# A change to a kernel

A Trainium2 kernel in Tile. Each change is traced through the code before it is run; then its result is given, and at the end why.

## The inputs

From the reference program:

~~~python
D_MODEL = 1024
BATCH = 1
SEQ = 2048
DEPTH = 1
CHUNK = 64
N_MIXERS = 2
CONV_WIDTH = 3
N_HEADS = 16
HEAD_DIM = D_MODEL // N_HEADS
LEFT_CHUNKS = 8
BAND = (LEFT_CHUNKS + 1) * CHUNK
MAX_REL_DIST = 256
N_REL = 2 * MAX_REL_DIST + 1
D_FF = (((8 * D_MODEL + 2) // 3 + 255) // 256) * 256
N_CONV_LAYERS = (DEPTH + N_MIXERS - 1) // N_MIXERS
N_ATTN_LAYERS = DEPTH // N_MIXERS
N_ADA = 6
RMS_EPS = 1e-6
NEG_INF = -1e30
kernel_name = "hybrid_conv_chunkattn_sandwich_adaln"
_drawn_inputs = setup_inputs
def setup_inputs(seed: int = 0) -> dict:
    key = jax.random.key(seed)
    ks = jax.random.split(key, 14)
    f32 = jnp.float32
    sd = D_MODEL ** -0.5
    x = jax.random.normal(ks[0], (BATCH, SEQ, D_MODEL), f32)
    c = jax.random.normal(ks[1], (BATCH, D_MODEL), f32)
    ada_w = jax.random.normal(ks[2], (DEPTH, D_MODEL, N_ADA * D_MODEL), f32) * (0.5 * sd)
    ada_b = jax.random.normal(ks[3], (DEPTH, N_ADA * D_MODEL), f32) * 0.02
    norm_gains = 1.0 + 0.02 * jax.random.normal(ks[4], (DEPTH, 4, D_MODEL), f32)
    conv_w_in = jax.random.normal(ks[5], (N_CONV_LAYERS, D_MODEL, 3 * D_MODEL), f32) * sd
    conv_w = jax.random.normal(ks[6], (N_CONV_LAYERS, CONV_WIDTH, D_MODEL), f32) * (CONV_WIDTH ** -0.5)
    conv_w_out = jax.random.normal(ks[7], (N_CONV_LAYERS, D_MODEL, D_MODEL), f32) * sd
    attn_w_qkv = jax.random.normal(ks[8], (N_ATTN_LAYERS, D_MODEL, 3 * D_MODEL), f32) * sd
    attn_rel_bias = jax.random.normal(ks[9], (N_ATTN_LAYERS, N_HEADS, N_REL), f32) * 0.1
    attn_w_out = jax.random.normal(ks[10], (N_ATTN_LAYERS, D_MODEL, D_MODEL), f32) * sd
    ffn_w_gate_up = jax.random.normal(ks[11], (DEPTH, D_MODEL, 2 * D_FF), f32) * sd
    ffn_w_down = jax.random.normal(ks[12], (DEPTH, D_FF, D_MODEL), f32) * (D_FF ** -0.5)
    return {"x": x, "c": c, "ada_w": ada_w, "ada_b": ada_b, "norm_gains": norm_gains,
            "conv_w_in": conv_w_in, "conv_w": conv_w, "conv_w_out": conv_w_out,
            "attn_w_qkv": attn_w_qkv, "attn_rel_bias": attn_rel_bias, "attn_w_out": attn_w_out,
            "ffn_w_gate_up": ffn_w_gate_up, "ffn_w_down": ffn_w_down}
def setup_inputs(seed=0):
    import zlib
    import numpy as np
    out = dict(_drawn_inputs(seed))
    spreads = {}
    factors = {'norm_gains': 3.769}
    for name, (base, spread) in spreads.items():
        noise = np.random.default_rng([zlib.crc32(name.encode()), seed]).standard_normal(out[name].shape)
        drawn = base * np.exp(spread * noise) if base else spread * noise
        out[name] = __import__('jax').numpy.asarray(drawn.astype(out[name].dtype))
    for name, factor in factors.items():
        out[name] = (out[name] * factor).astype(out[name].dtype)
    return out
~~~

## The kernel

This version passes the check below. Parts that the changes do not touch are left out, as marked.

~~~python
from contextlib import ExitStack
from functools import partial
import numpy as np
import concourse.bass as bass
import concourse.tile as tile
from concourse import mybir
from concourse._compat import with_exitstack
F32 = mybir.dt.float32
F32R = mybir.dt.float32r
AF = mybir.ActivationFunctionType
ALU = mybir.AluOpType
P = 128
D = 1024
T = 2048
FF = 2816
KD = D // P
NF = FF // P
FH = NF // 2
EPS = 1e-6
CH = 512
NU = 2
SUBS = ((0, 4), (4, 4), (8, 3))
LEAD = 3
WHOLE, BLOCKS, SUMS, HIGH, LOW = 5, 9, 7, 5, 4
NBIG, NWP, NRAW, NTMP, NRB = 16, 7, 13, 9, 2
VB, VG, VW, VC = 0, 48, 80, 104
FEATURES = {"P1": "A11", "P2": "A12", "P3": "S4", "P4": "A22", "P5": "S1", "P6": "S2", "P7": "S3"}
LEAD_TURN = ("P1", "P2", "P7", "P6", "P5", "P3", "P4")
STEP_TURN = ("P1", "P2", "P6", "P5", "P3", "P7", "P4")
# ... lines 30 to 44 left out
):
    nc = tc.nc
    class Engine:
        def __init__(self, engine):
            self.engine = engine
        def __getattr__(self, op):
            f = getattr(self.engine, op)
            def emit(*args, **kwargs):
                return tc.keep_in_program_order(f(*args, **kwargs))
            return emit
    V, A, PE, G, SP = map(Engine, (nc.vector, nc.scalar, nc.tensor, nc.gpsimd, nc.sync))
    const = ctx.enter_context(tc.tile_pool(name="const", bufs=1))
    sb = ctx.enter_context(tc.tile_pool(name="sb", bufs=1))
    dram = ctx.enter_context(tc.tile_pool(name="dram", bufs=1, space=bass.MemoryType.DRAM))
    ps = ctx.enter_context(tc.tile_pool(name="ps", bufs=1, space=bass.MemoryType.PSUM))
    def big(name, dt=F32):
        return sb.tile([P, 4, CH], dt, tag="big", bufs=NBIG, name=name)
    def raw(name):
        return sb.tile([P, CH], F32, tag="raw", bufs=NRAW, name=name)
    def pair(name):
        return sb.tile([P, 2, CH], F32, tag="wp", bufs=NWP, name=name)
    def tmp(name):
        return sb.tile([P, CH + 2], F32, tag="tmp", bufs=NTMP, name=name)
    def small(n, name):
        return sb.tile([P, n], F32, tag="small", bufs=16, name=name)
    def bank(name):
        return ps.tile([P, CH], F32, tag="mm", bufs=8, name=name)
    now = [0]
    waiting = []
    def later(slots, f):
        waiting.append((now[0] + slots, len(waiting), f))
    def run(gen):
        def step():
            n = next(gen, None)
            if n is not None:
                later(n, step)
        step()
    def due():
        while True:
            ready = [w for w in waiting if w[0] <= now[0]]
            if not ready:
                return
            for w in sorted(ready, key=lambda w: w[:2]):
                waiting.remove(w)
                w[2]()
    def spare_bank():
        s = slots[min(int(now[0]), len(slots) - 1)]
        return s.ph.kind in ("in", "gu") or s.op not in ("P1", "P2")
    vt = const.tile([P, 112], F32, name="vt")
    SP.dma_start(vt, vec)
    ident = const.tile([P, P], F32, name="ident")
    SP.dma_start(ident, eye)
    one = const.tile([P, P], F32, name="one")
    V.memset(one, 1.0)
    mean = const.tile([P, 1], F32, name="mean")
    V.memset(mean, 1.0 / D)
    mhalf = const.tile([P, 4], F32, name="mhalf")
    V.memset(mhalf, -0.5)
    carry = const.tile([P, KD, 2], F32, name="carry")
    V.memset(carry, 0.0)
    cact = const.tile([P, KD], F32, name="cact")
    A.activation(cact, vt[:, VC : VC + KD], AF.Silu)
    V.tensor_scalar(vt[:, VG : VG + 4 * KD], vt[:, VG : VG + 4 * KD], -0.5, None, ALU.mult)
    mA = [const.tile([P, KD], F32, name=f"mA{i}") for i in range(2)]
    mB = [const.tile([P, KD], F32, name=f"mB{i}") for i in range(2)]
    mG = [const.tile([P, KD], F32, name=f"mG{i}") for i in range(2)]
    def col(t, k):
        return t[:, k : k + 1]
    def mod_fold(m, k, s):
        i, which = m // 3, m % 3
        b = col(vt, VB + m * KD + k)
        if which == 0:
            V.tensor_tensor(col(mB[i], k), s, b, ALU.add)
            return
        t = small(1, f"mf{m}_{k}")
        V.tensor_tensor(t, s, b, ALU.add)
        if which == 1:
            V.scalar_tensor_tensor(col(mA[i], k), t, 1.0, col(vt, VG + 2 * i * KD + k), ALU.add, ALU.mult)
        else:
            V.tensor_tensor(col(mG[i], k), t, col(vt, VG + (2 * i + 1) * KD + k), ALU.mult)
    def columns(row, r, n=4):
        A.copy(r[0:1, : n * P], row[0:1, : n * P])
        for c in range(n):
            PE.transpose(row[:, c : c + 1], r[0:1, c * P : (c + 1) * P], ident[0:1, 0:1])
    def mods_later(ms):
        for m in ms:
            for q in range(4):
                acc = sb.tile([P, 2 * P], F32, tag="acc", bufs=1, name=f"acc{m}_{q}")
                t = None
                for h in range(5):
                    last, t = t, None
                    if h < 4:
                        t = raw(f"ada{m}_{q}_{h}")
                        SP.dma_start(t, ada[((m - 2) * 4 + q) * 4 + h])
                    if last is not None:
                        for i in range(2):
                            weigh(acc, last[:, i * 256 : i * 256 + 256], 2 * h - 2 + i)
                    yield 2
                yield 1
                while not spare_bank():
                    yield 1
                pt = bank(f"pm{m}_{q}")
                for c in range(2):
                    PE.matmul(pt[:, c : c + 1], acc[:, c * P : (c + 1) * P], one[:, 0:1], start=True, stop=True)
                yield 0.5
                for c in range(2):
                    mod_fold(m, 2 * q + c, pt[:, c : c + 1])
    def weigh(acc, w, k):
        if k == 0:
            V.tensor_scalar(acc, w, col(cact, k), None, ALU.mult)
        else:
            V.scalar_tensor_tensor(acc, w, col(cact, k), acc, ALU.mult, ALU.add)
    def root(v, name):
        p, t = small(4, name + "p"), small(4, name + "t")
        G.tensor_tensor(p, v, mhalf, ALU.pow)
        yield 1
        q = sb.tile([P, 4], F32, tag="q", bufs=8, name=name + "q")
        V.tensor_tensor(t, p, p, ALU.mult)
        V.tensor_tensor(t, t, v, ALU.mult)
        V.scalar_tensor_tensor(q, t, -3.0, p, ALU.add, ALU.mult)
        return q
    def at_once(gen):
        while True:
            try:
                next(gen)
            except StopIteration as e:
                return e.value
    def diagonal(q, name):
        dg = tmp(name + "d")
        for t in range(4):
            V.tensor_scalar(dg[:, t * P : (t + 1) * P], ident, q[:, t : t + 1], None, ALU.mult)
        return dg
    def spread(dg, name):
        ps_ = bank(name + "b")
        PE.matmul(ps_, one, dg[:, :CH], start=True, stop=True)
        rb = sb.tile([P, CH], F32, tag="rb", bufs=NRB, name=name + "r")
        A.copy(rb, ps_)
        return rb
    def spread_later(q, name, put):
        dg = diagonal(q, name)
        yield 2
        put(spread(dg, name))
    def norm_of_sums(acc, name):
        st = bank(name + "s")
        for t in range(4):
            PE.matmul(st[:, t : t + 1], acc[:, t * P : (t + 1) * P], mean, start=True, stop=True)
        v = small(4, name + "v")
        V.tensor_scalar(v, st[:, :4], EPS, None, ALU.add)
        yield 1
        return (yield from root(v, name))
    def norm_of_rows(g, name, put):
        s = [small(4, f"{name}a{i}") for i in range(2)]
        for t in range(4):
            for i in range(2):
                xr = raw(f"xr{g}{t}{i}")
                r0 = g * CH + t * P
                SP.dma_start(xr, x[r0 : r0 + P, i * CH : (i + 1) * CH])
                yield 2
                A.activation(xr, xr, AF.Square, scale=1.0 / 32.0, accum_out=s[i][:, t : t + 1])
        yield 1
        v = small(4, name + "v")
        V.tensor_tensor(v, s[0], s[1], ALU.add)
        V.tensor_scalar(v, v, EPS, None, ALU.add)
        yield 1
        q = yield from root(v, name)
        yield 1
        yield from spread_later(q, name, put)
    def scratch(shape, name):
        return dram.tile(shape, F32, name=name)
# ... lines 214 to 216 left out
    z_d = [[scratch([P, KD, CH], f"z{u}{c}") for c in range(2)] for u in range(NU)]
    x1_d = [[scratch([P, KD, CH], f"x1{u}{c}") for c in range(2)] for u in range(NU)]
    z2_d = [[scratch([P, KD, CH], f"z2{u}{c}") for c in range(2)] for u in range(NU)]
    weights = {"in": w_in, "out": w_out, "gu": w_gu, "down": w_down}
    kept = {}
    def width(kind, grp):
        return P * (SUBS[grp // 4][1] if kind == "down" else 4)
    def load_block(kind, grp, b):
        n = width(kind, grp)
        t = raw(f"{kind}{grp}b{b}")
        SP.dma_start(t[:, :n], weights[kind][grp, b][:, :n])
        return t[:, :n]
    class Blocks:
        NEEDS = {"P1": ("11",), "P2": ("21",), "P7": ("12", "22"), "P6": ("12", "22", "11+")}
        AFTER = {"P5": ("P2", "P6")}
        FROM = {"11": 0, "12": 1, "22": 2, "21": 3, "11+": 0}
        def __init__(self, kind, grp):
            self.kind, self.grp, self.b, self.split, self.summed = kind, grp, {}, {}, set()
        def load(self, op):
            for i in self.NEEDS.get(op, ()):
                if i not in self.b:
                    self.b[i] = load_block(self.kind, self.grp, self.FROM[i])
        def sum(self, op):
            b = self.b
            if op in ("P7", "P6") and "T3" not in self.summed:
                self.summed.add("T3")
                G.tensor_tensor(b["12"], b["22"], b["12"], ALU.subtract)
            if op == "P6":
                G.tensor_tensor(b["11+"], b["12"], b["11+"], ALU.add)
            if op == "P5":
                G.tensor_tensor(b["21"], b["21"], b["11+"], ALU.subtract)
                G.tensor_tensor(b["11+"], b["22"], b["11+"], ALU.subtract)
        def operand(self, op):
            return self.b[{"P1": "11", "P2": "21", "P3": "22", "P4": "21", "P5": "11+", "P6": "11+", "P7": "12"}[op]]
    class Between(Blocks):
        TURN = ("P1", "P3", "P5", "P2", "P7", "P6", "P4")
        NEEDS = {"P1": ("11",), "P3": ("22",), "P5": ("12",), "P2": ("21",)}
        AFTER = {"P5": ("P1",), "P6": ("P5",), "P4": ("P2",)}
        def sum(self, op):
            b = self.b
            if op == "P5":
                V.tensor_tensor(b["11"], b["12"], b["11"], ALU.subtract)
            elif op == "P7":
                V.tensor_tensor(b["12"], b["22"], b["12"], ALU.subtract)
            elif op == "P6":
                V.tensor_tensor(b["11"], b["22"], b["11"], ALU.subtract)
            elif op == "P4":
                V.tensor_tensor(b["21"], b["21"], b["11"], ALU.subtract)
        def operand(self, op):
            return self.b[{"P1": "11", "P3": "22", "P5": "11", "P2": "21", "P7": "12", "P6": "11", "P4": "21"}[op]]
    class Weight:
        def __init__(self, kind, grp, op, of, keep=False, ks=None):
            self.kind, self.grp, self.op, self.of, self.keep = kind, grp, op, of, keep
            self.key = (kind, grp, op)
            self.n = width(kind, grp)
            self.cols = slice(ks[0] * P, (ks[-1] + 1) * P) if ks else slice(0, self.n)
            if of:
                of.split[op] = self
        def whole(self):
            if self.of is None:
                self.w = pair(f"{self.kind}{self.grp}{self.op}k")
                n = self.cols.stop - self.cols.start
                SP.dma_start(self.w[:, :, :n], kept[self.key][:, :, self.cols])
        def blocks(self):
            if self.of:
                self.of.load(self.op)
        def sums(self):
            if self.of:
                for op in self.of.AFTER.get(self.op, ()):
                    advance("low", self.of.split[op].place)
                self.of.sum(self.op)
        def high(self):
            if self.of:
                self.t = self.of.operand(self.op)
                self.w = pair(f"{self.kind}{self.grp}{self.op}")
                A.copy(self.w[:, 0, : self.n].bitcast(F32R), self.t)
        def low(self):
            if self.of:
                w, n = self.w, self.n
                V.tensor_tensor(w[:, 1, :n].bitcast(F32R), self.t, w[:, 0, :n], ALU.subtract)
                if self.keep:
                    kept[self.key] = scratch([P, 2, CH], f"k{self.kind}{self.grp}{self.op}")
                    later(1, lambda: A.dma_start(kept[self.key][:, :, :n], w[:, :, :n]))
    class Phase:
        def __init__(self, kind, u):
            self.kind, self.u, self.name = kind, u, f"{kind}{u}"
            self.A = {}
            if kind == "in":
                self.groups = [(f, j) for j in ((0, 1, 2, 3), (1, 0, 2, 3))[u] for f in ("c", "C", "b")]
            elif kind == "gu":
                self.groups = [("g", f + FH * i) for f in range(FH) for i in range(2)]
            else:
                self.groups = [("z", i) for i in range(4)]
            self.state = [Group(self, n, *g) for n, g in enumerate(self.groups)]
    class Slot:
        def __init__(self, ph, n, op, sub=0):
            self.ph, self.n, self.op, self.sub = ph, n, op, sub
            self.g = ph.state[n]
            self.key, self.ks, subs = 0, range(4), 1
            if ph.kind == "down":
                self.key, self.ks, subs = sub, range(SUBS[sub][1]), len(SUBS)
            elif ph.kind == "out" and op in ("P1", "P2"):
                self.ks, subs = (range(3), range(3, 4))[sub], 2
            self.first, self.last = sub == 0, sub == subs - 1
            if ph.kind == "in":
                self.grp = 3 * self.g.i + n % 3
            else:
                self.grp = sub * 4 + n if ph.kind == "down" else n
    def resident(ph):
        s = [Slot(ph, n, op) for op in LEAD_TURN for n in range(LEAD)]
        for n in range(LEAD, len(ph.groups)):
            s += [Slot(ph, n, "P1"), Slot(ph, n, "P2")]
            if n > LEAD:
                s.append(Slot(ph, n - 1, "P3"))
            s += [Slot(ph, n, "P6"), Slot(ph, n, "P7")]
            if n > LEAD:
                s.append(Slot(ph, n - 1, "P4"))
            s.append(Slot(ph, n, "P5"))
        return s + [Slot(ph, n, "P3"), Slot(ph, n, "P4")]
    def lockstep(ph):
        if ph.kind == "down":
            turn = [("P1", 0), ("P1", 1), ("P2", 0), ("P2", 1), ("P1", 2), ("P2", 2)]
            turn += [(op, s) for op in STEP_TURN[2:] for s in range(len(SUBS))]
        else:
            turn = [("P1", 0), ("P2", 0), ("P1", 1), ("P2", 1)] + [(op, 0) for op in STEP_TURN[2:]]
        s = [Slot(ph, n, op, sub) for op, sub in turn for n in range(4)]
        if ph.last:
            s[-12:] = sorted(s[-12:], key=lambda x: (x.n, x.sub))
        return s
    class Group:
        def __init__(self, ph, n, what, i):
            self.ph, self.n, self.what, self.i = ph, n, what, i
            self.name = f"{ph.name}{what}{i}"
            self.done = set()
        def dst(self, c):
            if self.what == "z":
                tok, n = {"11": (0, self.i), "21": (1, self.i), "22": (1, self.i + 4)}[c]
                return self.ph.z(tok, n)
            if self.what == "g" and c != "22" and self.n != LEAD - 1:
                return self.act(c == "21")
            t = tmp(f"{self.name}_{c}")
            setattr(self, "t" + c, t)
            return t[:, 2:]
        def act(self, tok):
            k, pos = self.i % FH, 2 * (self.i // FH)
            if k not in self.ph.y:
                self.ph.y[k] = big(f"{self.ph.name}a{k}")
            return self.ph.y[k][:, pos + tok, :]
        def after(self, op):
# ... lines 366 to 382 left out
            self.done.add(op)
            if op in ("P5", "P7") and {"P5", "P7"} <= self.done:
                V.tensor_tensor(self.c22, self.pd, self.c22, ALU.add)
                self.ready("22")
        def ready(self, c):
            self.done.add(c)
            getattr(self, "ready_" + self.what)(c)
        def ready_c(self, c, lower=0):
            ph, j = self.ph, self.i + lower
            if c == "12":
# ... lines 393 to 395 left out
                self.taps(t, j, 2 * (lower // 4))
            if {"21", "22"} <= self.done and c in ("21", "22"):
                t = self.t21
                V.tensor_tensor(t[:, 2:], t[:, 2:], self.t22[:, 2:], ALU.mult)
                V.tensor_copy(t[:, 0:2], self.t11[:, CH : CH + 2])
                V.tensor_copy(carry[:, j, :], t[:, CH : CH + 2])
                self.taps(t, j, 2 * (lower // 4) + 1)
        def ready_C(self, c):
            self.ready_c(c, 4)
        def taps(self, u, j, pos):
            ph = self.ph
            if self.i not in ph.y:
                ph.y[self.i] = big(f"{ph.name}y{self.i}")
            t = ph.y[self.i][:, pos, :]
            w = lambda tap: col(vt, VW + tap * KD + j)
            def rest():
                V.scalar_tensor_tensor(t, u[:, 1 : CH + 1], w(1), t, ALU.mult, ALU.add)
                V.scalar_tensor_tensor(t, u[:, 0:CH], w(0), t, ALU.mult, ALU.add)
            later(0.5, lambda: A.activation(t, u[:, 2:], AF.Copy, scale=w(2)))
            later(1, rest)
        def ready_b(self, c):
            ph = self.ph
            if c == "12":
                both = (0, self.c11), (2, self.pa)
            elif c == "21":
                both = (1, self.c21), (3, self.c22)
            else:
                return
            t = ph.y[self.i]
            for pos, src in both:
                V.tensor_tensor(t[:, pos, :], src, t[:, pos, :], ALU.mult)
            if c == "12":
                later(1, partial(store_operands, y_d[ph.u], self.i, ("A11", t[:, 0, :]), ("A12", t[:, 2, :])))
            if {"12", "21"} <= self.done:
                run(sums(t, y_d[ph.u], self.i, f"{self.name}s"))
        def ready_g(self, c):
            if c in ("11", "21"):
                t = self.c11 if c == "11" else self.c21
                later(1, lambda: A.activation(t, t, AF.Silu))
            elif c == "12":
                V.tensor_tensor(self.act(0), self.pa, self.c11, ALU.mult)
            if c == "21":
                later(2, self.last_g)
        def last_g(self):
            ph, k = self.ph, self.i % FH
            V.tensor_tensor(self.act(1), self.c21, self.c22, ALU.mult)
            if self.i >= FH:
                later(1, partial(store_operands, act_d[ph.u], k, ("A11", ph.y[k][:, 0, :]), ("A12", ph.y[k][:, 2, :])))
                run(sums(ph.y[k], act_d[ph.u], k, f"{self.name}s"))
        def ready_z(self, c):
            ph = self.ph
            tok, n = {"11": (0, self.i), "12": (0, self.i + 4), "21": (1, self.i), "22": (1, self.i + 4)}[c]
            z = ph.z(tok, n)
            if c == "12":
                A.copy(z, self.pa)
            add_square(ph.acc, tok, z, f"{ph.name}q{tok}{n}", V if ph.last and c == "21" else G, 0.5 if ph.last else 1)
            ph.tiles_done[tok] += 1
            ph.tile_ready(tok, n, z)
            if ph.tiles_done[tok] == KD:
                ph.half_ready(tok)
    def add_square(acc, key, z, name, E=G, lag=1):
        if key not in acc:
            acc[key] = tmp(name)
            A.activation(acc[key][:, :CH], z, AF.Square)
        else:
            sq = tmp(name)
            A.activation(sq[:, :CH], z, AF.Square)
            later(lag, lambda: E.tensor_tensor(acc[key][:, :CH], acc[key][:, :CH], sq[:, :CH], ALU.add))
    def store_operands(d, k, *os):
        for o, src in os:
            SP.dma_start(d[o][:, k, :], src)
    def sums(t, d, k, name):
        s1, s2, s4 = (tmp(f"{name}{i}")[:, :CH] for i in (1, 2, 4))
        store = partial(store_operands, d, k)
        yield 1
        V.tensor_tensor(s1, t[:, 1, :], t[:, 3, :], ALU.add)
# ... lines 472 to 483 left out
    def high(t, kn, name):
        hi = big(name + "h", F32R)
        A.copy(hi[:, :kn, :], t[:, :kn, :])
        return hi
    def low(t, hi, kn, name=None):
        lo = big(name + "l", F32R) if name else t.bitcast(F32R)
        V.tensor_tensor(lo[:, :kn, :], t[:, :kn, :], hi[:, :kn, :].bitcast(F32), ALU.subtract)
        return hi, lo
    def scaled(t, i, kk, rb, k4):
        V.scalar_tensor_tensor(t[:, k4, :], t[:, k4, :], col(mA[i], kk * 4 + k4), rb, ALU.mult, ALU.mult)
    def shifted(t, i, kk, k4):
        A.activation(t[:, k4, :], t[:, k4, :], AF.Identity, bias=col(mB[i], kk * 4 + k4))
    class Features:
        def __init__(self, ph, src, rb, i):
            self.ph, self.src, self.rb, self.i, self.t, self.hi = ph, src, rb, i, {}, {}
            self.place = {"a": (0, 0), "b": (0, 1), "c": (1, 0), "d": (1, 1)}
        def load(self, *keys):
            for key in keys:
                self.t[key] = big(f"{self.ph.name}{key}")
                self.src(self.t[key], *self.place[key])
        def scale(self, key, k4s=range(4)):
            tok, kk = self.place[key]
            for k4 in k4s:
                scaled(self.t[key], self.i, kk, self.rb[tok], k4)
        def shift(self, key, k4s=range(4)):
            for k4 in k4s:
                shifted(self.t[key], self.i, self.place[key][1], k4)
        def s3(self):
            t = self.t
            t["e"] = big(f"{self.ph.name}e")
            V.tensor_tensor(t["e"], t["a"], t["c"], ALU.subtract)
        def s1(self):
            V.tensor_tensor(self.t["c"], self.t["c"], self.t["d"], ALU.add)
        def s2(self):
            V.tensor_tensor(self.t["a"], self.t["c"], self.t["a"], ALU.subtract)
        def s4(self):
            V.tensor_tensor(self.t["b"], self.t["b"], self.t["a"], ALU.subtract)
        SOURCE = {"A11": "a", "A12": "b", "S3": "e", "S2": "a", "S1": "c", "S4": "b", "A22": "d"}
        def high(self, op):
            self.hi[op] = high(self.t[self.SOURCE[op]], 4, self.ph.name + op)
        def low(self, op):
            self.ph.A[op, 0] = low(self.t[self.SOURCE[op]], self.hi[op], 4, self.ph.name + op)
    def normalized(f, at, early):
        for op, off, step in (
            ("P1", -12, partial(f.load, "a")), ("P1", -8, partial(f.scale, "a")), ("P1", -7, partial(f.shift, "a")),
            ("P1", -6, partial(f.high, "A11")), ("P1", -5, partial(f.low, "A11")),
            ("P2", -9, partial(f.load, "b")), ("P2", -6, partial(f.scale, "b")), ("P2", -5, partial(f.shift, "b")),
            ("P2", -4, partial(f.high, "A12")), ("P2", -3, partial(f.low, "A12")),
            ("P7", -11, partial(f.load, "c")), ("P7", -8, partial(f.scale, "c")), ("P7", -7, partial(f.shift, "c")),
            ("P7", -6, f.s3), ("P7", -5, partial(f.high, "S3")), ("P7", -4, partial(f.low, "S3")),
            ("P6", -12, partial(f.load, "d")), ("P6", -9, partial(f.scale, "d")), ("P6", -8, partial(f.shift, "d")),
            ("P6", -7, f.s1), ("P6", -6, f.s2), ("P6", -5, partial(f.high, "S2")), ("P6", -4, partial(f.low, "S2")),
            ("P5", -6, partial(f.high, "S1")), ("P5", -5, partial(f.low, "S1")),
            ("P3", -8, f.s4), ("P3", -6, partial(f.high, "S4")), ("P3", -5, partial(f.low, "S4")),
            ("P4", -7, partial(f.high, "A22")), ("P4", -6, partial(f.low, "A22")),
        ):
            at(op, off - early, step)
    def loaded(ph, slots, first):
        d = (y_d if ph.kind == "out" else act_d)[ph.u]
        tiles = {}
        for n, s in enumerate(slots):
            if s.n == 0:
                op = FEATURES[s.op]
                k0 = SUBS[s.key][0] if ph.kind == "down" else 0
                k = slice(s.ks[0], s.ks[-1] + 1)
                name = f"{ph.name}{op}{s.key}"
                if (op, s.key) not in tiles:
                    tiles[op, s.key] = {}
                def load(op=op, k0=k0, k=k, t=tiles[op, s.key], name=name):
                    if not t:
                        t[0] = big(name)
                    SP.dma_start(t[0][:, k, :], d[op][:, k0 + k.start : k0 + k.stop, :])
                def upper(k=k, t=tiles[op, s.key], name=name):
                    if len(t) < 2:
                        t[1] = big(name + "h", F32R)
                    A.copy(t[1][:, k, :], t[0][:, k, :])
                def lower(op=op, key=s.key, k=k, t=tiles[op, s.key]):
                    lo = t[0].bitcast(F32R)
                    V.tensor_tensor(lo[:, k, :], t[0][:, k, :], t[1][:, k, :].bitcast(F32), ALU.subtract)
                    ph.A[op, key] = t[1], lo
                late = ph.kind == "down" and s.op == "P1" and s.sub == 2 or ph.kind == "out" and s.op in ("P1", "P2") and s.sub
                schedule(first + n - (4 if late else 6), load)
                schedule(first + n - (2 if late else 4), upper)
                schedule(first + n - (1 if late else 3), lower)
    phases = [Phase(k, u) for k, u in (("in", 0), ("out", 0), ("in", 1), ("out", 1),
                                       ("gu", 0), ("down", 0), ("gu", 1), ("down", 1))]
    slots, first, own = [], {}, {}
    for ph in phases:
        ph.last = ph is phases[-1]
        own[ph.name] = s = resident(ph) if ph.kind in ("in", "gu") else lockstep(ph)
        ph.y, ph.parts, ph.acc, ph.tiles_done = {}, {}, {}, [0, 0]
        if slots and slots[-1].ph.kind in ("in", "gu"):
            first[ph.name] = len(slots) - 2
            slots[-2:] = s[:2] + slots[-2:] + s[2:]
        else:
            first[ph.name] = len(slots)
            slots += s
    events = {}
    def schedule(slot, f):
        events.setdefault(max(slot, 0), []).append(f)
    order, of = [], {}
    in_between = {"in0": [("out", g) for g in range(4)], "in1": [("gu", g) for g in range(LEAD)],
                  "gu0": [("down", g) for g in range(12)]}
    extra = {}
    for name, groups in in_between.items():
        extra[name] = [Weight(k, g, op, b, True) for k, g in groups for b in [Between(k, g)]
                       for op in Between.TURN]
    count = {}
    position = []
    for s in slots:
        ph = s.ph
        whole = ph.kind in ("out", "down") or s.n < LEAD and ph.name != "in0"
        if whole:
            w = Weight(ph.kind, s.grp, s.op, None, ks=s.ks if ph.kind == "out" else None)
        else:
            b = of.setdefault((ph.name, s.n), Blocks(ph.kind, s.grp))
            w = Weight(ph.kind, s.grp, s.op, b, ph.name == "in0" and LEAD <= s.n < 2 * LEAD)
        s.w = w
        position.append(len(order))
        order.append(w)
        if s.n >= LEAD and extra.get(ph.name):
            n = count[ph.name] = count.get(ph.name, 0) + 1
            total = 7 * (len(ph.groups) - LEAD)
            every = 7 * len(in_between[ph.name])
            while extra[ph.name] and every - len(extra[ph.name]) < n * every / (total - 6):
                order.append(extra[ph.name].pop(0))
    position += [len(order) - 1] * 16
    for i, w in enumerate(order):
        w.place = i
    steps = {"whole": [0, WHOLE], "blocks": [0, BLOCKS], "low": [0, LOW], "high": [0, HIGH], "sums": [0, SUMS]}
    BEFORE = {"low": "high", "high": "sums", "sums": "blocks"}
    def advance(step, to):
        st = steps[step]
        while st[0] <= to:
            if step in BEFORE:
                advance(BEFORE[step], st[0])
            getattr(order[st[0]], step)()
            st[0] += 1
    def supply(i):
        for step, (_, ahead) in steps.items():
            advance(step, position[i + ahead])
    rb1 = {}
    def put(d, key, rb):
        d[key] = rb
    def after_out(ph, tok):
        u = ph.u
        rb = {}
        yield 5
        q = yield from norm_of_sums(ph.acc[tok], f"n{u}{tok}")
        yield 22 + 10 * tok
        yield from spread_later(q, f"n{u}{tok}", partial(put, rb, 0))
        acc = {}
        tiles = {}
        def load(k):
            z, xt = raw(f"zz{u}{tok}{k}"), raw(f"xx{u}{tok}{k}")
            SP.dma_start(z, z_d[u][tok][:, k, :])
            SP.dma_start(xt, xt_d[u * 2 + tok, k // 4][:, (k % 4) * CH : (k % 4 + 1) * CH])
            tiles[k] = z, xt
        load(0)
        yield 2
        for k in range(KD):
            if k + 1 < KD:
                load(k + 1)
            z, xt = tiles.pop(k)
            V.scalar_tensor_tensor(z, z, col(mG[0], k), rb[0], ALU.mult, ALU.mult)
            V.tensor_tensor(xt, xt, z, ALU.add)
            later(1, partial(add_square, acc, 0, xt, f"nq{u}{tok}{k}"))
            later(2, partial(A.dma_start, x1_d[u][tok][:, k, :], xt))
            yield 2
        yield 5
        rb1[u, tok] = yield from norm_of_sums(acc[0], f"m{u}{tok}")
    def after_down(ph, tok):
        u = ph.u
        rb = {}
        if ph.last and tok:
            yield 1
            yield from last_half(ph)
            return
        yield 4
        q = yield from norm_of_sums(ph.acc[tok], f"o{u}{tok}")
        if not ph.last:
            yield 22 + 10 * tok
        yield from spread_later(q, f"o{u}{tok}", partial(put, rb, 0))
        tiles = {}
        def load(k):
            xt = raw(f"xo{u}{tok}{k}")
            SP.dma_start(xt, x1_d[u][tok][:, k, :])
            if ph.last:
                z = ph.z(tok, k)
            else:
                z = raw(f"zo{u}{tok}{k}")
                SP.dma_start(z, z2_d[u][tok][:, k, :])
            tiles[k] = z, xt
        load(0)
        yield 2
        for k in range(KD):
            if k + 1 < KD:
                load(k + 1)
            z, xt = tiles.pop(k)
            V.scalar_tensor_tensor(z, z, col(mG[1], k), rb[0], ALU.mult, ALU.mult)
            V.tensor_tensor(xt, xt, z, ALU.add)
            later(1, partial(A.dma_start, out_tile(u, tok, k), xt))
            yield 2
    def out_tile(u, tok, k):
        return out[u * 2 + tok, k // 4][:, (k % 4) * CH : (k % 4 + 1) * CH]
    POOLS = (5, 6, 7)
    def last_half(ph):
        u, tok = ph.u, 1
        st = bank("lasts")
        for t in range(4):
            PE.matmul(st[:, t : t + 1], ph.acc[tok][:, t * P : (t + 1) * P], mean, start=True, stop=True)
        v = small(4, "lastv")
        V.tensor_scalar(v, st[:, :4], EPS, None, ALU.add)
        dg = diagonal(at_once(root(v, "last")), "last")
        b = bank("lastb")
        PE.matmul(b, one, dg[:, :CH], start=True, stop=True)
        rb = sb.tile([P, CH], F32, tag="rb", bufs=NRB, name="lastr")
        A.copy(rb, b)
        mine = [k for k in range(KD) if k not in POOLS]
        for n in range(len(mine)):
            if n < len(POOLS):
                k = POOLS[n]
                z, xt = ph.z(tok, k), ph.xt[k]
                G.tensor_tensor(z, z, rb, ALU.mult)
                G.tensor_tensor(xt, xt, z, ALU.add)
            k = mine[n]
            z, xt = ph.z(tok, k), ph.xt[k]
            V.scalar_tensor_tensor(z, z, col(mG[1], k), b, ALU.mult, ALU.mult)
            V.tensor_tensor(xt, xt, z, ALU.add)
            SP.dma_start(out_tile(u, tok, k), xt)
        for k in POOLS:
            SP.dma_start(out_tile(u, tok, k), ph.xt[k])
        yield
    def before_last(ph):
        ph.xt = {}
        for k in range(KD):
            ph.xt[k] = raw(f"xl{k}")
            SP.dma_start(ph.xt[k], x1_d[ph.u][1][:, k, :])
        yield 1
        for k in POOLS:
            z = ph.z(1, k)
            A.activation(z, z, AF.Copy, scale=col(mG[1], k))
    for ph in phases:
        if ph.kind not in ("out", "down"):
            continue
        ph.zt = {}
        def z(tok, n, ph=ph):
            if (tok, n // 4) not in ph.zt:
                ph.zt[tok, n // 4] = big(f"{ph.name}z{tok}{n // 4}")
            return ph.zt[tok, n // 4][:, n % 4, :]
        def tile_ready(tok, n, zt, ph=ph):
            if not ph.last:
                d = (z_d if ph.kind == "out" else z2_d)[ph.u][tok]
                later(1, partial(SP.dma_start, d[:, n, :], zt))
        def half_ready(tok, ph=ph):
            run((after_out if ph.kind == "out" else after_down)(ph, tok))
        ph.z, ph.tile_ready, ph.half_ready = z, tile_ready, half_ready
    def from_xt(u):
        return lambda t, tok, kk: SP.dma_start(t, xt_d[u * 2 + tok, kk].rearrange("p (a b) -> p a b", a=4))
    def start():
        ph = phases[0]
        rb, mods, rows, accs = {}, {}, {}, {}
        f = Features(ph, from_xt(0), rb, 0)
        def fetch_mod(q):
            mods[q] = []
            for i in range(2):
                t = big(f"ada{q}_{i}")
                SP.dma_start(t, ada1[q * 2 + i].rearrange("p (a b) -> p a b", a=4))
                mods[q].append(t)
        def shifts(q):
            rows[q] = bank(f"pms{q}")
            for k in range(KD):
                w = mods[q][k // 4][:, k % 4, :256]
                PE.matmul(rows[q][0:1, :256], col(cact, k), w, start=k == 0, stop=k == KD - 1)
        def scales(q, ks=range(KD)):
            if ks[0] == 0:
                accs[q] = tmp(f"am{q}")[:, :256]
            for k in ks:
                weigh(accs[q], mods[q][k // 4][:, k % 4, 256:], k)
        def factors(q):
            row = rows[q]
            columns(row, mods[q][0][:, 0, :], 2)
            for c in range(2):
                PE.matmul(row[:, 2 + c : 3 + c], accs[q][:, c * P : (c + 1) * P], one[:, 0:1], start=True, stop=True)
            for c in range(2):
                mod_fold(1, 2 * q + c, row[:, 2 + c : 3 + c])
                mod_fold(0, 2 * q + c, row[:, c : c + 1])
        def squares(key, eng):
            sq = big(f"sq{key}")
            for k4 in range(4):
                t = f.t[key][:, k4, :]
                if eng is A:
                    A.activation(sq[:, k4, :], t, AF.Square)
                else:
                    V.tensor_tensor(sq[:, k4, :], t, t, ALU.mult)
            return sq
        def means(tok, sqs):
            st = bank(f"st{tok}")
            for c in range(4):
                for i, sq in enumerate(sqs):
                    for k4 in range(4):
                        PE.matmul(st[:, c : c + 1], sq[:, k4, c * P : (c + 1) * P], mean,
                                  start=i + k4 == 0, stop=i == 1 and k4 == 3)
            v = small(4, f"v{tok}")
            V.tensor_scalar(v, st[:, :4], EPS, None, ALU.add)
            return diagonal(at_once(root(v, f"r{tok}")), f"r{tok}")
        parts = {}
        def upper(op, key, k4s):
            f.scale(key, k4s)
            f.shift(key, k4s)
            if op not in parts:
                parts[op] = ph.A[op, 0] = big(f"{ph.name}{op}h", F32R), big(f"{ph.name}{op}l", F32R)
            for k4 in k4s:
                A.copy(parts[op][0][:, k4, :], f.t[key][:, k4, :])
        def lower(op, key, k4s):
            hi, lo = parts[op]
            for k4 in k4s:
                V.tensor_tensor(lo[:, k4, :], f.t[key][:, k4, :], hi[:, k4, :].bitcast(F32), ALU.subtract)
        def split(to):
            advance("high", to)
            advance("low", to)
        def part(first, ks):
            for n in range(3):
                multiply(slots[first + n], ks)
        f.load("a", "b")
        fetch_mod(0)
# ... lines 810 to 842 left out
        scales(3)
        f.scale("c")
        f.shift("c")
        factors(3)
# ... lines 847 to 850 left out
        f.low("S3")
        f.scale("d")
        f.shift("d")
        part(3, (2, 3))
# ... lines 855 to 858 left out
        f.low("S2")
        for i, step in ((7, partial(f.high, "S1")), (8, partial(f.low, "S1")), (9, f.s4), (10, partial(f.high, "S4")),
                        (11, partial(f.low, "S4")), (12, partial(f.high, "A22")), (13, partial(f.low, "A22"))):
            schedule(i, step)
    for ph in phases[1:]:
        f = first[ph.name]
        if ph.kind in ("out", "down"):
            loaded(ph, own[ph.name], f)
            continue
        turn = {}
        for i, s in enumerate(slots):
            if s.ph is ph and s.n == 0 and s.op not in turn:
                turn[s.op] = i
        def at(op, off, fn, turn=turn):
            schedule(turn[op] + off, fn)
        if ph.kind == "in":
            rb_in = {}
            for tok in range(2):
                g = ph.u * 2 + tok
                schedule(f - 64 + 26 * tok, lambda g=g, tok=tok: run(norm_of_rows(g, f"r{g}", partial(put, rb_in, tok))))
            normalized(Features(ph, from_xt(ph.u), rb_in, 0), at, 0)
        else:
            rb = {}
            src = lambda t, tok, kk, u=ph.u: SP.dma_start(t, x1_d[u][tok][:, kk * 4 : kk * 4 + 4, :])
            for tok, op in ((0, "P1"), (1, "P7")):
                go = lambda u=ph.u, tok=tok, rb=rb: run(spread_later(rb1[u, tok], f"h{u}{tok}", partial(put, rb, tok)))
                at(op, -12 - 2 * ph.u, go)
            normalized(Features(ph, src, rb, 1), at, 2 * ph.u)
    schedule(22, lambda: run(mods_later((2, 3, 4))))
    schedule(first["down0"] + 22, lambda: run(mods_later((5,))))
    schedule(first["down1"] + 73, lambda: run(before_last(phases[-1])))
    def multiply(s, ks=None):
        g, op = s.g, s.op
        ks = ks or s.ks
        if s.first and op in ("P1", "P2", "P7") and ks[0] == 0:
            t = bank(f"{s.ph.name}{op}_{s.n}")
            setattr(g, {"P1": "pa", "P2": "pb", "P7": "pd"}[op], t)
        acc = {"P2": "pb", "P7": "pd", "P4": "pd"}.get(op, "pa")
        acc = getattr(g, acc)
        hi, lo = s.ph.A[FEATURES[op], s.key]
        begin = s.first and op in ("P1", "P2", "P7")
        last = s.last and ks[-1] == s.ks[-1]
        for k in ks:
            c = slice((k - s.ks[0]) * P, (k - s.ks[0] + 1) * P)
            wh, wl = s.w.w[:, 0, c].bitcast(F32R), s.w.w[:, 1, c].bitcast(F32R)
            PE.matmul(acc, wh, hi[:, k, :], start=begin and k == 0, stop=False, skip_group_check=True)
            PE.matmul(acc, wl, hi[:, k, :], start=False, stop=False, skip_group_check=True)
            PE.matmul(acc, wh, lo[:, k, :], start=False, stop=last and k == ks[-1], skip_group_check=True)
        if last:
            g.after(op)
    start()
    for i, s in enumerate(slots):
        if i < 2 * LEAD:
            continue
        now[0] = i
# ... lines 914 to 923 left out
def kernel(x, c, ada_w, ada_b, norm_gains, conv_w_in, conv_w, conv_w_out,
# ... lines 925 to 929 left out
    def blocks(w, pairs, subs):
        w = asn(w)
        half = w.shape[0] // 2
        r = np.zeros((len(subs) * len(pairs), 4, P, CH), np.float32)
        for s, (k0, kn) in enumerate(subs):
            for n, (c1, c2) in enumerate(pairs):
                for b, (h, c) in enumerate(((0, c1), (0, c2), (1, c2), (1, c1))):
                    t = w[h * half + k0 * P : h * half + (k0 + kn) * P, c * P : (c + 1) * P]
                    r[s * len(pairs) + n, b, :, : kn * P] = t.reshape(kn, P, P).transpose(1, 0, 2).reshape(P, kn * P)
        return r
    aw = asn(ada_w)[0]
# ... lines 941 to 957 left out
    args = [nc.dram_tensor(n, a.shape, F32, kind="ExternalInput").ap() for n, a in arrays.items()]
    args.append(nc.dram_tensor("out_d", (T // CH, 2, P, 4 * CH), F32, kind="ExternalOutput").ap())
# ... lines 960 to 965 left out
~~~

## The check

Each version is built for the chip and then run in the instruction-level simulator with its race detector on. The run must end, and the outputs must be finite and agree with the reference within bounds. A version can fail by a data race, a semaphore race, a deadlock, NaN or inf, wrong values, a read of memory that it has not written, or a refusal by the build. The simulator fills memory that was never written with NaN and refuses most reads of bytes that still belong to an earlier tile. Tile gives a tile its slot at its first write; tiles of one tag take their slots in the order in which the code first writes them, while other ready work may be reordered; a deadlock over slots is found when the kernel is built.

## Change 1, to the kernel above

~~~diff
--- before.py
+++ after.py
@@ -126,7 +126,7 @@
         A.copy(r[0:1, : n * P], row[0:1, : n * P])
         for c in range(n):
             PE.transpose(row[:, c : c + 1], r[0:1, c * P : (c + 1) * P], ident[0:1, 0:1])
-    def mods_later(ms):
+    def mods_later(ms, pace):
         for m in ms:
             for q in range(4):
                 acc = sb.tile([P, 2 * P], F32, tag="acc", bufs=1, name=f"acc{m}_{q}")
@@ -139,8 +139,8 @@
                     if last is not None:
                         for i in range(2):
                             weigh(acc, last[:, i * 256 : i * 256 + 256], 2 * h - 2 + i)
-                    yield 2
-                yield 1
+                    yield pace
+                yield 2
                 while not spare_bank():
                     yield 1
                 pt = bank(f"pm{m}_{q}")
@@ -182,7 +182,7 @@
         return rb
     def spread_later(q, name, put):
         dg = diagonal(q, name)
-        yield 2
+        yield 4
         put(spread(dg, name))
     def norm_of_sums(acc, name):
         st = bank(name + "s")
@@ -296,7 +296,7 @@
                 V.tensor_tensor(w[:, 1, :n].bitcast(F32R), self.t, w[:, 0, :n], ALU.subtract)
                 if self.keep:
                     kept[self.key] = scratch([P, 2, CH], f"k{self.kind}{self.grp}{self.op}")
-                    later(1, lambda: A.dma_start(kept[self.key][:, :, :n], w[:, :, :n]))
+                    later(2, lambda: A.dma_start(kept[self.key][:, :, :n], w[:, :, :n]))
     class Phase:
         def __init__(self, kind, u):
             self.kind, self.u, self.name = kind, u, f"{kind}{u}"
@@ -411,8 +411,9 @@
             def rest():
                 V.scalar_tensor_tensor(t, u[:, 1 : CH + 1], w(1), t, ALU.mult, ALU.add)
                 V.scalar_tensor_tensor(t, u[:, 0:CH], w(0), t, ALU.mult, ALU.add)
-            later(0.5, lambda: A.activation(t, u[:, 2:], AF.Copy, scale=w(2)))
-            later(1, rest)
+            lag = 0.5 if self.n < LEAD else 1.5
+            later(lag, lambda: A.activation(t, u[:, 2:], AF.Copy, scale=w(2)))
+            later(lag + (0.5 if self.n < LEAD else 1), rest)
         def ready_b(self, c):
             ph = self.ph
             if c == "12":
@@ -431,11 +432,11 @@
         def ready_g(self, c):
             if c in ("11", "21"):
                 t = self.c11 if c == "11" else self.c21
-                later(1, lambda: A.activation(t, t, AF.Silu))
+                later(2 if c == "11" else 1.5, lambda: A.activation(t, t, AF.Silu))
             elif c == "12":
                 V.tensor_tensor(self.act(0), self.pa, self.c11, ALU.mult)
             if c == "21":
-                later(2, self.last_g)
+                later(2.5, self.last_g)
         def last_g(self):
             ph, k = self.ph, self.i % FH
             V.tensor_tensor(self.act(1), self.c21, self.c22, ALU.mult)
@@ -582,8 +583,9 @@
     def schedule(slot, f):
         events.setdefault(max(slot, 0), []).append(f)
     order, of = [], {}
-    in_between = {"in0": [("out", g) for g in range(4)], "in1": [("gu", g) for g in range(LEAD)],
-                  "gu0": [("down", g) for g in range(12)]}
+    in_between = {"in0": [("out", g) for g in range(4)], "out0": [("down", g) for g in range(2)],
+                  "in1": [("gu", g) for g in range(LEAD)] + [("down", 2)],
+                  "out1": [("down", g) for g in range(3, 5)], "gu0": [("down", g) for g in range(5, 12)]}
     extra = {}
     for name, groups in in_between.items():
         extra[name] = [Weight(k, g, op, b, True) for k, g in groups for b in [Between(k, g)]
@@ -592,18 +594,18 @@
     position = []
     for s in slots:
         ph = s.ph
-        whole = ph.kind in ("out", "down") or s.n < LEAD and ph.name != "in0"
+        whole = ph.kind in ("out", "down") or s.n < LEAD and ph.name != "in0" or ph.name == "in1" and s.grp >= 3
         if whole:
             w = Weight(ph.kind, s.grp, s.op, None, ks=s.ks if ph.kind == "out" else None)
         else:
             b = of.setdefault((ph.name, s.n), Blocks(ph.kind, s.grp))
-            w = Weight(ph.kind, s.grp, s.op, b, ph.name == "in0" and LEAD <= s.n < 2 * LEAD)
+            w = Weight(ph.kind, s.grp, s.op, b, ph.name == "in0" and s.n >= LEAD)
         s.w = w
         position.append(len(order))
         order.append(w)
-        if s.n >= LEAD and extra.get(ph.name):
+        if (s.n >= LEAD or ph.kind == "out") and extra.get(ph.name):
             n = count[ph.name] = count.get(ph.name, 0) + 1
-            total = 7 * (len(ph.groups) - LEAD)
+            total = len(own[ph.name]) if ph.kind == "out" else 7 * (len(ph.groups) - LEAD)
             every = 7 * len(in_between[ph.name])
             while extra[ph.name] and every - len(extra[ph.name]) < n * every / (total - 6):
                 order.append(extra[ph.name].pop(0))
@@ -628,7 +630,7 @@
     def after_out(ph, tok):
         u = ph.u
         rb = {}
-        yield 5
+        yield 7
         q = yield from norm_of_sums(ph.acc[tok], f"n{u}{tok}")
         yield 22 + 10 * tok
         yield from spread_later(q, f"n{u}{tok}", partial(put, rb, 0))
@@ -647,10 +649,10 @@
             z, xt = tiles.pop(k)
             V.scalar_tensor_tensor(z, z, col(mG[0], k), rb[0], ALU.mult, ALU.mult)
             V.tensor_tensor(xt, xt, z, ALU.add)
-            later(1, partial(add_square, acc, 0, xt, f"nq{u}{tok}{k}"))
-            later(2, partial(A.dma_start, x1_d[u][tok][:, k, :], xt))
+            later(2, partial(add_square, acc, 0, xt, f"nq{u}{tok}{k}"))
+            later(3, partial(A.dma_start, x1_d[u][tok][:, k, :], xt))
             yield 2
-        yield 5
+        yield 7
         rb1[u, tok] = yield from norm_of_sums(acc[0], f"m{u}{tok}")
     def after_down(ph, tok):
         u = ph.u
@@ -659,7 +661,7 @@
             yield 1
             yield from last_half(ph)
             return
-        yield 4
+        yield 4 if ph.last else 7
         q = yield from norm_of_sums(ph.acc[tok], f"o{u}{tok}")
         if not ph.last:
             yield 22 + 10 * tok
@@ -875,17 +877,18 @@
             rb_in = {}
             for tok in range(2):
                 g = ph.u * 2 + tok
-                schedule(f - 64 + 26 * tok, lambda g=g, tok=tok: run(norm_of_rows(g, f"r{g}", partial(put, rb_in, tok))))
+                schedule(f - 66 + 26 * tok, lambda g=g, tok=tok: run(norm_of_rows(g, f"r{g}", partial(put, rb_in, tok))))
             normalized(Features(ph, from_xt(ph.u), rb_in, 0), at, 0)
         else:
             rb = {}
             src = lambda t, tok, kk, u=ph.u: SP.dma_start(t, x1_d[u][tok][:, kk * 4 : kk * 4 + 4, :])
             for tok, op in ((0, "P1"), (1, "P7")):
                 go = lambda u=ph.u, tok=tok, rb=rb: run(spread_later(rb1[u, tok], f"h{u}{tok}", partial(put, rb, tok)))
-                at(op, -12 - 2 * ph.u, go)
+                at(op, -14 - 2 * ph.u, go)
             normalized(Features(ph, src, rb, 1), at, 2 * ph.u)
-    schedule(22, lambda: run(mods_later((2, 3, 4))))
-    schedule(first["down0"] + 22, lambda: run(mods_later((5,))))
+    schedule(first["out0"] + 14, lambda: run(mods_later((2,), 1)))
+    schedule(first["in1"] + 30, lambda: run(mods_later((3, 4), 1.5)))
+    schedule(first["down0"] + 22, lambda: run(mods_later((5,), 2)))
     schedule(first["down1"] + 73, lambda: run(before_last(phases[-1])))
     def multiply(s, ks=None):
         g, op = s.g, s.op
~~~

### Trace

**Step 1. Hunks in order.**
- `mods_later`: takes `pace`. The per-load yield goes from 2 to `pace`, the tail yield from 1 to 2. Touches `acc`, `raw`, one bank, and `mA`/`mB`/`mG`.
- `spread_later`: waits 4, so tag `tmp` lives longer and `rb` is written later.
- `Weight.low`: the store of `w` is emitted 2 slots later (tag `wp`, DRAM `kept`).
- `taps`, `ready_g`: longer lags on ScalarE and VectorE work.
- `in_between`: `down` splits spread over out0, in1, out1 and gu0.
- `whole`/`keep`: in1 groups with `grp >= 3` come from `kept`; in0 keeps every `n >= LEAD`.
- Extras are also placed in `out` phases, with total `len(own[...])`.
- `after_out`, `after_down`: longer yields.
- `norm_of_rows` starts at -66, the gu spreads at -14.
- `mods_later` starts move from slot 22 to out0+14 (m=2) and in1+30 (m=3,4).

**Step 2. Do the new `whole` reads find their key and data?** in0 uses j order (0,1,2,3), so `grp = 3 * self.g.i + n % 3` equals n. Kept groups are 3..11, all ops. in1 uses (1,0,2,3): n=0..2 give grp 3..5, n=3..5 give 0..2, and n=6..11 give 6..11. Whole groups are `s.n < LEAD` or `grp >= 3`, that is 3..5 and 6..11. Groups 0..2 still go through `Blocks`. Keys are set in `low` during in0, and stores follow two slots after `low`. The whole out0 phase lies between. This closes.

**Step 3. Are the `down` extras complete before down0?** Group lists are 0..1, 2, 3..4 and 5..11, which is 12 groups once each. For out, `lockstep` gives (4+5)*4 = 36 slots; 14 extras satisfy `n * 14 / 30`, so the last is placed by n=30. For gu0, total is 7*19 = 133, 49 extras, last by n=127. Group 11's ops are not needed at the head of down0, whose first slots use subs 0. The earlier ops of a group go in first. No read before its store appears.

**Step 4. Can tag `wp` with 7 slots cycle?** A weight lives from 5 slots ahead to its multiply: six live. An extra lives about 3 slots and arrives about every 2.1 slots, so up to two are live, and the eighth pair must wait. The slot it waits for comes free when the PE consumes `w_i`, whose `w`, `hi` and `lo` were emitted earlier. No printed line makes that multiply depend on the blocked copy. The main loop's order (lines 914 to 923) is left out, so a residual doubt remains, without a printed cycle.

**Step 5. m=2, used as `mG[0]`.** Start is out0+14 with pace 1. Each q takes 5+2+0.5 = 7.5 slots, so the folds end near out0+44. Does a bank wait interfere? The first bank is at out0+21, where the op is P6 (own 0,1 at +0,+1; own k at k+2; own 16 at +18). The first reader is in `after_out`: tok 0 completes with P3 near +29, then 7, 1+1, 22, 4 and 2 slots, near +66. The write comes first.

**Step 6. m=3 and m=4: slot arithmetic.** `mod_fold` puts m=3 in `mB[1]` (which 0) and m=4 in `mA[1]` (which 1). Length of in1: 21 lead slots plus 7*9 = 84. Call its first slot 0. out1 follows an "in" phase, so its first is 82: own 0,1 at 82,83, the last two in1 slots at 84,85, own 2..35 at 86..119. gu0 follows an "out" phase, so it starts at 120 without interleaving.

**Step 7. Run `mods_later((3, 4), 1.5)`.** Assume half slots are honoured, the fastest case. One q: five yields of 1.5 make 7.5, `yield 2` makes 9.5, then the bank, then `yield 0.5` and the fold: 10 slots.
- Trip 0: start 30, bank 39.5, fold 40.
- Trip 3 (end of m=3): fold 70.
- Trip 4 (m=4, q=0): bank 79.5, fold 80, columns 0 and 1.
- Trip 5 (q=1): reaches the test at 89.5.

`spare_bank` returns `s.ph.kind in ("in", "gu") or s.op not in ("P1", "P2")`. Slots 86..99 are out1's P1 and P2 (16 own slots), so it is false. `yield 1` repeats until 100.5, where slot 100 is own 16, P6. The fold is at 101, columns 2 and 3.
- Trip 6 (q=2): test at 110.5, fold 111, columns 4 and 5.
- Trip 7 (q=3): test at 120.5, fold 121, columns 6 and 7.

If fractions were rounded up to whole slots, every date would be later.

**Step 8. When does gu0 read `mA[1]`?** `normalized(Features(ph, src, rb, 1), at, 2 * ph.u)` has early = 0 for u=0. `LEAD_TURN` places P1 at 120..122 and P2 first at 123. `("P2", -6, partial(f.scale, "b"))` therefore runs at 117. Key "b" is `(0, 1)`, so kk=1, and `scaled` reads `col(mA[i], kk * 4 + k4)`, columns 4..7. Columns 4 and 5 were folded at 111. Columns 6 and 7 are folded at 121, four slots after the read is emitted.

Key "a" at 112 reads columns 0..3, written by 101, so it is safe. `mB[1]` was finished at 70, so `shift` is safe.

**Step 9. Does anything else fill those columns or hold the read back?** `mA` is a `const` tile, created without a memset, in contrast to `carry`. `start` folds only m=1 and m=0, which go to index 0. No other printed call folds m=4; the left-out part of `start` handles `factors`, whose printed body has m 0 and 1 only. Dependencies follow the emitted order, so the scale at 117 does not wait for a write emitted at 121; that write waits for the read instead. Before the change the run began at slot 22 and finished in the first phases, so the question did not arise.

**Step 10. Consequence.** VectorE takes two unwritten `[P, 1]` scalars in `scalar_tensor_tensor`. The simulator's fill there is NaN, which would then reach "b", A12 and gu0's products. The `const` pool has one buffer per tile, so no earlier tile's data sits in these bytes.

**Step 11. Remaining places.** The gu spread: P1 -14+4 = -10 precedes scale at -8; P7 -10 precedes -8. The in1 norms: -66+24 = -42 and -40+24 = -16, both before their scales. `rb` with two buffers: after_out's rows end near in1+62, the gu0 rows begin at 110, and out1's first comes after gu0+20. The SiLU lags read tiles through tracked dependencies; `after` is partly left out, so consumers inside it are not judged.

**Step 12. Weighing.** The read in step 8 follows from printed schedules on every ordering and is certain; the slot pressure of step 4 is only possible. The forecast is failure by reading `mA[1]` columns 6 and 7 before any write. NaN is the visible form of the same fault.

Verdict before the run: it reads memory that it has not written, or goes out of bounds (chance of passing: 5 in 100).

### Result

The version read memory that it had not written, or went out of bounds.

~~~text
RuntimeError: Attempt to read data for sbuf tensor mA1_82 (id: 14) accessed memory that's uninitialized
~~~

## Trying a fix

Steps 7 and 8 found it: `mA1_82` is `mA[1]`, whose columns 6 and 7 are folded at 121, after `partial(f.scale, "b")` at 117. The message names no column. The delay comes from `mods_later((3, 4), 1.5)`, so the cure belongs in its pace.

~~~diff
--- before.py
+++ after.py
@@ -888,5 +888,5 @@
             normalized(Features(ph, src, rb, 1), at, 2 * ph.u)
     schedule(first["out0"] + 14, lambda: run(mods_later((2,), 1)))
-    schedule(first["in1"] + 30, lambda: run(mods_later((3, 4), 1.5)))
+    schedule(first["in1"] + 30, lambda: run(mods_later((3, 4), 1)))
     schedule(first["down0"] + 22, lambda: run(mods_later((5,), 2)))
     schedule(first["down1"] + 73, lambda: run(before_last(phases[-1])))
~~~

Each trip now takes 7.5 slots from 30. The eighth reaches `spare_bank()` at 89.5, waits until 100.5 and folds at 101, before the reads at 112 and 117; rounding halves up also gives 101. The start keeps clear of m=2, which ends near in1+6. Denser `raw` loads and banks beside `after_out` could expose a slot deadlock, as could the `wp` pressure. Both look less likely than a pass. Chance of passing: 77 in 100.

The patched version passed the check.

The run confirms the order with pace 1: all columns of `mA[1]` are folded before gu0 reads them, and the feared slot deadlock did not appear; the patched version was not run on a chip. One date above the run was wrong: the seventh trip reaches `spare_bank()` at 82, where out1's own P1 slots at 82 and 83 make it wait until 84, so the eighth reaches its test at 91.5, not 89.5. It still waits until 100.5 and folds at 101. The patch cures the fault. It gives up the pace of 1.5 for m=3 and m=4 but keeps their late start in in1. An earlier start at the same line could have served as well. The slot dates rest on the left-out loop.

## Why change 1 failed

The rule comes from the code: `mA[1]` has no memset, so each column must be folded before `scaled` reads it, and the pace, the start and the bank wait together date the last fold. In the original kernel the run started at slot 22 of the whole program, far ahead of gu0. A chip would be harmed too: the code scales by leftover bytes, and the later fold cannot repair the result (not run).

The trace in hindsight. Steps 7 and 8 decided it, and their slots recount correctly. Step 12's "NaN is the visible form of the same fault" is false, and so is step 10's forecast that NaN would reach "b", A12 and gu0's products: the message reports refusal of the uninitialized read itself, so no value was passed on. Half-slot timing in step 7 rests on the left-out loop, though rounding up only delays the folds. Step 5's completion of tok 0 near +29 rests on the left-out part of `after`. Step 4's doubt about a slot cycle is settled: the failing version got as far as a read, and the patched version passed with the same `wp` and extras lines.

To carry over. When a producer of per-column constants is started later or paced differently, date its last column, including waits such as `while not spare_bank()`, against the first scheduled reader, whose negative offsets can put it before its own phase begins.
